# A change to a kernel

A Trainium2 kernel in raw Bass. Each change is traced through the code before it is run; then its result is given, and at the end why.

## The inputs

From the reference program:

~~~python
D_MODEL = 1024
BATCH = 1
SEQ = 256
DEPTH = 2
HEAD_DIM = 64
N_HEADS = D_MODEL // HEAD_DIM
MIX_WIDTH = N_HEADS * HEAD_DIM
N_MIXERS = 3
Q_BLOCK = 128
ROPE_THETA = 10000.0
EPS = 1e-6
NEG_INF = -1e30
BIG = 1e30
SCALE = HEAD_DIM ** -0.5
NSA_KV_HEADS = 4
NSA_CMP_LEN = 32
NSA_CMP_STRIDE = 16
NSA_SLC_LEN = 64
NSA_TOPK = 16
NSA_WINDOW = 512
NSA_Q_BLOCK = 64
A_IN = MIX_WIDTH + 6 * NSA_KV_HEADS * HEAD_DIM + 3 * N_HEADS + MIX_WIDTH
SWA_KV_HEADS = 2
SWA_WINDOW = 128
B_IN = MIX_WIDTH + 2 * SWA_KV_HEADS * HEAD_DIM + MIX_WIDTH
C_IN = 3 * MIX_WIDTH + N_HEADS + MIX_WIDTH
DEPTH_2 = 1
CHUNK = 64
N_META = 16
QBLK = 128
SB_HEADS = 8
SB_HEAD_DIM = D_MODEL // SB_HEADS
DF_HEADS = 8
DF_HEAD_DIM = D_MODEL // (2 * DF_HEADS)
SB_W = SB_HEADS * SB_HEAD_DIM
DF_QK_W = DF_HEADS * 2 * DF_HEAD_DIM
DF_V_W = DF_HEADS * 2 * DF_HEAD_DIM
IN_W = 3 * SB_W + 2 * DF_QK_W + DF_V_W
D_FF = -(-(8 * D_MODEL) // (3 * 256)) * 256
_drawn_inputs = setup_inputs
def setup_inputs(seed=0):
    out = dict(first_inputs(seed))
    for name, value in second_inputs(seed + 1).items():
        if name != "x":
            out[name + "_2"] = value
    return out
def setup_inputs(seed=0):
    import zlib
    import numpy as np
    out = dict(_drawn_inputs(seed))
    spreads = {}
    factors = {'norm_gains': 6.056,
     'a_q_gain': 8.0,
     'a_k_gain': 8.0,
     'a_cmp_pos': 3.177,
     'b_q_gain': 8.0,
     'b_k_gain': 8.0,
     'b_sinks': 64.0,
     'b_gate_2': 22.488,
     'lam_q1_2': 24.248,
     'subln_g_2': 71.064,
     'meta_2': 8.0,
     'norm_mix_g_2': 8.0,
     'w_gate_2': 4.451,
     'lam_k1_2': 7.657,
     'lam_q2_2': 8.0,
     'lam_k2_2': 8.0,
     'w_br_sb_2': 5.866,
     'norm_ffn_g_2': 8.0,
     'w_ffn_gate_2': 3.647,
     'w_ffn_up_2': 3.422,
     'w_ffn_down_2': 3.42}
    for name, (base, spread) in spreads.items():
        noise = np.random.default_rng([zlib.crc32(name.encode()), seed]).standard_normal(out[name].shape)
        drawn = base * np.exp(spread * noise) if base else spread * noise
        out[name] = jnp.asarray(drawn.astype(out[name].dtype))
    for name, factor in factors.items():
        out[name] = (out[name] * factor).astype(out[name].dtype)
    return out
~~~

## The kernel

This version passes the check below. Parts that the changes do not touch are left out, as marked.

~~~python
from contextlib import ExitStack
import numpy as np
import concourse.bass as bass
from concourse import mybir
F = mybir.dt.float32
R = mybir.dt.float32r
B16 = mybir.dt.bfloat16
I32 = mybir.dt.int32
ACT = mybir.ActivationFunctionType
ALU = mybir.AluOpType
X = mybir.AxisListType.X
P = 128
D = 1024
T = 256
# ... lines 15 to 17 left out
EPS = 1e-6
# ... lines 19 to 21 left out
D_FF = 2816
FFP = D_FF // 256
CMP = 15
RAW = 3
RING = 4
SLOT = 1024
# ... lines 28 to 30 left out
C_ID, C_CB, C_CM, C_BM, C_IF, C_END = 0, 128, 160, 192, 200, 232
# ... lines 32 to 37 left out
    for tt in range(2):
# ... lines 39 to 66 left out
        for half in range(2):
# ... lines 68 to 70 left out
        for half in range(2):
# ... lines 72 to 118 left out
def program(nc, io, out):
    chunks, first, NSUB = weight_plan(io)
# ... lines 121 to 125 left out
    with ExitStack() as ctx:
# ... lines 127 to 129 left out
        w_hi = sb("w_hi", [P, RING, SLOT], R)
        w_lo = sb("w_lo", [P, RING, SLOT], R)
# ... lines 132 to 138 left out
        xres = sb("xres", [P, 2, D])
        xn = sb("xn", [P, 2 * D])
        tmp = sb("tmp", [P, 1792])
        cst = sb("cst", [P, C_END])
# ... lines 143 to 150 left out
        ps = [pairs[i // 2][:, i % 2, :] for i in range(8)]
        S = {}
# ... lines 153 to 189 left out
        pc = ar[:, 1024:1536]
# ... lines 191 to 203 left out
        fin_g = ar[:, 11776:12800]
        fin_y = ar[:, 0:2048].rearrange("p (t n) -> p t n", t=2)
# ... lines 206 to 229 left out
        osd = sm[:, 672:720]
# ... lines 231 to 241 left out
        gain_row = tmp[:, 0:D]
        gain_in = ar[0:1, 4096:4096 + D]
# ... lines 244 to 254 left out
        ringed = [s for s in range(NSUB) if s not in AHEAD]
        ring_at = {s: k for k, s in enumerate(ringed)}
# ... lines 257 to 260 left out
        def split(ring, s):
            _, a, b = rawsub(s)
            if s in AHEAD:
                i = AHEAD.index(s) % 2
                t = (o2_hi if ring is w_hi else o2_lo)[:, 4 * i:4 * i + 4, :].rearrange("p a n -> p (a n)")
                return t[:, 0:a * b].rearrange("p (a b) -> p a b", a=a)
            if s == first["a_gl"]:
                lo = 0 if ring is w_hi else 48
                return w_hi[:, ring_at[s] % RING, 0:2 * a * b].rearrange("p (a b) -> p a b", a=a)[:, :, lo:lo + b]
            return ring[:, ring_at[s] % RING, 0:a * b].rearrange("p (a b) -> p a b", a=a)
# ... lines 271 to 278 left out
        def bc(ap, shape, at):
            return ap.unsqueeze(at).broadcast_to(shape)
        ctx.enter_context(nc.allow_low_precision(reason="float32r halves of exact splits"))
        block = ctx.enter_context(nc.Block())
        JOBS = [(qt, (a, a + 1), brs) for a in range(0, NH, 2) for qt, brs in ((1, (0,)), (1, (1,)), (0, (0, 1)))]
        JQ = 6
        LAG = 3
        J4 = 4
# ... lines 287 to 292 stand in the diff
            return 3 + min(max(j + 1, 0), 5 if j >= len(WIDE) else 4)
        def score_bank(j):
            return ps[2 + j % 2 if j < J4 else (j - J4) % 4]
        def score_banks(j):
# ... lines 297 to 304 left out
        def pt_wide(j, u):
            return NJ - NJ // 3 + 2 * j + u + 1
# ... lines 307 to 313 left out
        def _(sp):
            xd = io["x"].rearrange("b (t p) d -> p (b t) d", p=P)
            sp.dma_start(xres[:, 0, :], xd[:, 0, :]).then_inc(S["ld_x0"], 16)
            def rows(dst, src):
                sp.dma_start(dst, src).then_inc(S["ld_rows"], 16)
            def weights(n):
                view, a, b, subs, how, s0 = chunks[n]
                if n >= RAW:
                    sp.wait_ge(S["lo_ready"], chunks[n - RAW][5] + chunks[n - RAW][3])
                    if n - RAW in META_CHUNKS:
                        sp.wait_ge(S["raw_meta"], META_CHUNKS.index(n - RAW) + 1)
                sp.dma_start(raw[:, n % RAW, 0:a * b].rearrange("p (a b) -> p a b", a=a), view).then_inc(S[f"raw{n % RAW}"], 16)
            first_view = chunks[0][0]
            sp.dma_start(raw[:, 0, 0:SLOT].rearrange("p (a b) -> p a b", a=2), first_view[:, 0:2]).then_inc(S["raw_first"], 16)
            sp.dma_start(raw[:, 0, SLOT:2 * SLOT].rearrange("p (a b) -> p a b", a=2), first_view[:, 2:4]).then_inc(S["raw0"], 16)
            sp.dma_start(xres[:, 1, :], xd[:, 1, :]).then_inc(S["ld_x1"], 16)
            weights(1)
            for i, v in enumerate((io["a_q_gain"], None, io["b_q_gain"], io["b_k_gain"])):
                if v is None:
                    sp.dma_start(gb[:, 1:4, :], io["a_k_gain"].partition_broadcast(P)[:, 0]).then_inc(S["ld_gb"], 16)
                else:
                    j = (0, 0, 4, 5)[i]
                    sp.dma_start(gb[:, j, :], v.partition_broadcast(P)[:, 0]).then_inc(S["ld_gb"], 16)
# ... lines 337 to 340 left out
            sp.dma_start(ar[:, 0:G_END], io["c_stage"]).then_inc(S["ld_stage"], 16)
            sp.dma_start(sink, io["b_sinks"].partition_broadcast(P)[:, 0]).then_inc(S["ld_misc"], 16)
            sp.dma_start(sub_g[:, :], io["subln_g"].partition_broadcast(P)[:, 0]).then_inc(S["ld_misc"], 16)
            sp.dma_start(w2, io["a_cmp_w2"].rearrange("o k a n -> (o k a) n")).then_inc(S["ld_w2"], 16)
            for n in range(3, 5):
                weights(n)
            sp.wait_ge(S["n_tr"], 4)
            w1d = io["a_cmp_w1"].rearrange("o k (l p) n -> p (o k) l n", p=P)
            for k in range(2):
                sp.dma_start(w1[:, k], w1d[:, k]).then_inc(S["ld_w1"], 16)
            for n in range(5, len(chunks)):
                if n == 23:
                    sp.wait_ge(S["ot_lo"], 4)
                    sp.dma_start(meta_in, io["meta"]).then_inc(S["ld_meta"], 16)
                    for i, k in enumerate(("lam_q1", "lam_k1", "lam_q2", "lam_k2")):
                        sp.dma_start(lamv[:, i, :], io[k].partition_broadcast(P)[:, 0]).then_inc(S["ld_misc"], 16)
                weights(n)
                if n == len(chunks) - 20:
# ... lines 359 to 367 stand in the diff
            mm = nc.tensor.matmul
            def weights_ready(s):
                pe.wait_ge(S["hi_ready"], s + 1)
                pe.wait_ge(S["lo_ready"], s + 1)
            def three(o, lh, ll, rh, rl, start, stop):
                mm(o, lh, rh, start=start, stop=False)
                mm(o, lh, rl, start=False, stop=False)
                return mm(o, ll, rh, start=False, stop=stop)
            def meta_in_columns(s0, panel, half, o):
                for i in range(4):
                    kt = 4 * half + i
                    w = rawsub(s0 + 4 * panel + 2 * half + i // 2)[0]
                    for g in range(4):
                        last = mm(o[MP * g:MP * g + MP, 0:P], meta_keys(kt), w[:, i % 2, P * g:P * g + P], start=kt == 0, stop=kt == KT - 1)
# ... lines 382 to 387 left out
            def tm_half(s, j, kt, xh_, xl_, banks, width=512, k_first=0, k_last=KT - 1, free=None):
                wh, wl = split(w_hi, s), split(w_lo, s)
                for i, (lh, ll) in enumerate(zip(xh_(kt), xl_(kt))):
# ... lines 391 to 393 left out
                    last = three(o, lh, ll, wh[:, j, :], wl[:, j, :], kt == k_first, kt == k_last)
                return last
            def tm_panel(name_s, xh_, xl_, banks, width=512, rows=2, first_q=0, last_q=None):
                for q in range(first_q, KT // rows if last_q is None else last_q):
# ... lines 398 to 401 left out
                    last.then_inc(S["sub_used"], 1)
            def fm_tile(s, rhs_h, rhs_l, o):
                weights_ready(s)
                wh, wl = split(w_hi, s), split(w_lo, s)
                for kt in range(KT):
                    last = three(o, wh[:, kt, :], wl[:, kt, :], rhs_h(kt), rhs_l(kt), kt == 0, kt == KT - 1)
                last.then_inc(S["sub_used"], 1)
            def wide_tile(s, both, rhs_h, o):
                weights_ready(s)
                wh, wl = split(w_hi, s), split(w_lo, s)
                for kt in range(KT):
                    last = mm(o, wh[:, kt, :], both(kt), start=kt == 0, stop=kt == KT - 1, skip_group_check=True)
                    if kt < KT - 1:
                        mm(o[:, 0:T], wl[:, kt, :], rhs_h(kt), start=False, stop=False, skip_group_check=True)
                    if kt == KT - 2:
                        mm(o[:, 0:T], wl[:, kt + 1, :], rhs_h(kt + 1), start=False, stop=False, skip_group_check=True)
                last.then_inc(S["sub_used"], 1)
# ... lines 419 to 431 left out
            def first_panel(n, name_s, banks, meta=None):
                x_ = [hx(h_hi), hx(h_lo)]
                def rows(q, i):
                    s = name_s + q
                    wh, wl = split(w_hi, s), split(w_lo, s)
# ... lines 437 to 452 left out
                for q in range(4):
                    if q % 2 == 0:
                        pe.wait_ge(S["n_lo"], 4 * n + 2 + q // 2 + 1)
                    rows(q, 1).then_inc(S["sub_used"], 1)
# ... lines 457 to 474 left out
            def attention(z0):
# ... lines 476 to 503 left out
                def compressed_weights():
                    pe.wait_ge(S["cm_p"], 1)
                    sem, count = pt_done(3)
                    pe.wait_ge(S[sem], count)
                    for j in range(4):
                        last = nc.tensor.transpose(ps[5][:, P * j:P * j + P], pc[:, P * j:P * j + P], ident)
                    last.then_inc(S["cm_pt"], 1)
# ... lines 511 to 640 left out
            def out_projection(n, ready, base, step, s0, x, hi_lo):
# ... lines 642 to 655 left out
                def rows(q, tt):
                    s = s0 + 4 + q
                    wh, wl = split(w_hi, s), split(w_lo, s)
# ... lines 659 to 752 left out
            wh, wl = split(w_hi, za + 5), split(w_lo, za + 5)
# ... lines 754 to 1010 left out
            a_hi = o2_hi[:, :, :].rearrange("p a n -> p (a n)").rearrange("p (i f n) -> p i f n", i=4, f=2)
            a_lo = o2_lo[:, :, :].rearrange("p a n -> p (a n)").rearrange("p (i f n) -> p i f n", i=4, f=2)
# ... lines 1013 to 1020 left out
            def down(p, s):
                pe.wait_ge(S["f_lo"], max(p + 1, 2))
                for f in range(2):
                    weights_ready(s + f)
                    wh, wl = split(w_hi, s + f), split(w_lo, s + f)
                    for tt in range(2):
# ... lines 1027 to 1033 stand in the diff
                    if p == 2 and up:
                        act_transposes()
                    elif p == 2:
                        pe.wait_ge(S["f_g"], 2)
# ... lines 1038 to 1041 left out
                        s += 1
                for q in range(0 if p == 2 else p - 1, p):
                    down(q, s)
                    s += 2
# ... lines 1046 to 1059 stand in the diff
            A = nc.scalar.activation
            def split_hi_to(n):
                while nxt[0] < min(n, NSUB):
                    s = nxt[0]
# ... lines 1064 to 1068 left out
                    if slot_free(s):
                        act.wait_ge(S["sub_used"], slot_free(s))
                    nc.scalar.copy(split(w_hi, s), rawsub(s)[0]).then_inc(S["hi_ready"], 1)
                    nxt[0] += 1
            def norm_stats(n, tt, half):
                if n:
                    act.wait_ge(S["x_new"], 4 * n - 4 + 2 * tt + half + 1)
                elif half == 0:
                    act.wait_ge(S[f"ld_x{tt}"], 16)
                junk = ps[2 * half + tt if n else 6 * tt + half]
                A(junk[:, :], xres[:, tt, 512 * half:512 * half + 512], ACT.Square, scale=float(D) ** -0.5, accum_out=st_ss[:, n, tt, half:half + 1])\
# ... lines 1080 to 1095 left out
            def head_item(done, bank, nq, v_dst, v_src, nth, free_need):
                act.wait_ge(S["sub_used"], done)
# ... lines 1098 to 1105 left out
                A(tmp[:, 1024:1024 + nq], ps[bank][:, 0:nq], ACT.Square).then_inc(S["rp_act"], 1)
# ... lines 1107 to 1114 left out
            def q_hi(e, tt, half):
                act.wait_ge(S["tq_ps"], e + 1)
                b = tbank(0, e)[:, :].rearrange("p (a n) -> p a n", a=4)
                for u, (lo, inc) in enumerate(((0, "act"), (64, "tq_hi"))):
# ... lines 1119 to 1127 left out
            def z_tanh(phase, z0, f):
                act.wait_ge(S["sub_used"], z0 + f + 1)
                A(zs[:, f, :], z_bank(phase, f)[:, 0:T], ACT.Tanh, scale=0.5).then_inc(S["z_t"], 1)
# ... lines 1131 to 1135 left out
            def attention(z0):
                for j in range(NJ + LAG + 2):
                    if 1 <= j <= 2:
                        z_tanh(0, z0, 5 + j)
                    v = j - LAG
                    if 0 <= v < NJ and v % 3 != 2:
# ... lines 1142 to 1145 left out
                        nc.scalar.copy(xn[:, 512 * k:512 * k + 512], ps[4 + v % 2][:, :]).then_inc(S["pt_sb"], 1)
                    if j < NJ:
# ... lines 1148 to 1154 left out
                        for i in range(4 // (qt + 1)):
                            A(t[:, w * i:w * i + w], b[:, w * i:w * i + w], ACT.Exp, bias=nmax[:, c + i:c + i + 1], accum_out=sums[:, c + i:c + i + 1])\
                                .then_inc(S["p_exp" if i == 4 // (qt + 1) - 1 else "act"], 1)
                    if j == 1:
                        act.wait_ge(S["cm_sub"], 1)
                        A(pc, pc, ACT.Exp).then_inc(S["cm_exp"], 1)
                    q = quad_at(j)
                    if q is not None:
                        output_hi(0, q)
                    split_hi_to(z0 + z_done(j) + RING)
# ... lines 1165 to 1171 stand in the diff
                    v = j - LAGW
                    if 0 <= v < n:
                        for u in range(2):
                            act.wait_ge(S["pt_ps"], NJ + 2 * v + u + 1)
# ... lines 1176 to 1181 stand in the diff
                        nb = 4 // (qt + 1)
                        act.wait_ge(S["s_max"], NJ + j + 1)
                        if j >= 3:
                            act.wait_ge(S["pt_ps"], NJ + 2 * j - 4)
                        c = 8 * (j % 4)
                        b, t = score_banks(j), p_buf[j % 3]
                        A(facs[:, 32 + c:32 + c + 2 * nb], facs[:, 32 + c:32 + c + 2 * nb], ACT.Exp).then_inc(S["act"], 1)
                        for u in range(2):
                            for i in range(nb):
                                r = c + nb * u + i
                                A(t[:, 512 * u + w * i:512 * u + w * i + w], b[:, u, w * i:w * i + w], ACT.Exp, bias=nmax[:, r:r + 1],
                                  accum_out=sums[:, r:r + 1]).then_inc(S["p_exp" if i == nb - 1 else "act"], 1)
                    if j == 0:
                        z_tanh(1, z0, 3)
# ... lines 1196 to 1199 left out
                    split_hi_to(z0 + z_done_wide(j) + RING)
# ... lines 1201 to 1208 left out
            act.dma_start(cst[:, :], io["c_keep"]).then_inc(S["ld_cst"], 16)
            act.wait_ge(S["conv"], 2)
            A(sm[:, 0:1], sm[:, 540:541], ACT.Sin).then_inc(S["act"], 1)
# ... lines 1212 to 1219 left out
            A(tmp[:, 0:128], tmp[:, 128:256], ACT.Sin).then_inc(S["staged"], 1)
# ... lines 1221 to 1240 left out
            act.wait_ge(S["sub_used"], first["a_gl"] + 1)
# ... lines 1242 to 1248 left out
            A(sm[:, 48:144], sm[:, 48:144], ACT.Tanh, scale=0.5).then_inc(S["gl_t"], 1)
# ... lines 1250 to 1252 left out
            A(xg, xg, ACT.Tanh, scale=0.7978845608028654).then_inc(S["cm_t"], 1)
# ... lines 1254 to 1275 left out
            A(ar[0:META, 4096:5120], meta_in, ACT.Square, accum_out=m_st[:, 0:1]).then_inc(S["m_sq"], 1)
# ... lines 1277 to 1293 left out
            for j in range(2):
                split_hi_to(first["sv"] + 4 * j + 4 + RING - 1)
                act.wait_ge(S["sub_used"], first["sv"] + 4 * j + 4)
# ... lines 1297 to 1300 left out
            for f in range(8):
                split_hi_to(first["sq"] + f + RING)
                act.wait_ge(S["sub_used"], first["sq"] + f + 1)
                A(sqT[:, f, :], ps[f % 4][:, 0:T], ACT.Copy, scale=float(P) ** -0.5).then_inc(S["fm_act"], 1)
            def z_exp(quad, hh):
# ... lines 1306 to 1309 left out
                A(l, ps[ZB[hh]][:, 0:l.shape[-1]], ACT.Abs).then_inc(S["zb_abs"], 1)
                act.wait_ge(S["zb_abs"], 2 * (5 * quad + hh) + 1)
                A(l, l, ACT.Exp, scale=-1.0).then_inc(S["zb_abs"], 1)
            def z_logs(quad):
                act.wait_ge(S["zb_abs"], 10 * quad + 10)
                for hh in range(5):
                    A(zb_log(hh), zb_log(hh), ACT.Ln, bias=1.0).then_inc(S["zb_ln"], 1)
# ... lines 1317 to 1320 left out
            def z_weights(quad, hh):
                act.wait_ge(S["zb_la"], 5 * quad + hh + 1)
                a = xn[:, 384 * hh:384 * hh + (384 if hh < 4 else T)]
                A(a, a, ACT.Exp).then_inc(S["zb_a"], 1)
# ... lines 1325 to 1383 left out
            A(lam[:, 2:4], lam[:, 0:2], ACT.Exp).then_inc(S["lam"], 1)
            def df_squares(h):
                act.wait_ge(S["d_o"], h + 1)
                for tt in range(2):
# ... lines 1388 to 1390 left out
                    A(xn[:, 1280:1280 + P], odf[:, tt, P * h:P * h + P], ACT.Square, accum_out=osd[:, n:n + 1]).then_inc(S["odn_sq"], 1)
            for u in range(16):
# ... lines 1393 to 1398 left out
                A(t[:, 0:160], b[:, 0:160], ACT.Exp, bias=nmax[:, 2 * u:2 * u + 1], accum_out=sums[:, 2 * u:2 * u + 1]).then_inc(S["act"], 1)
                A(t[:, 160:448], b[:, 160:448], ACT.Exp, bias=nmax[:, 2 * u + 1:2 * u + 2], accum_out=sums[:, 2 * u + 1:2 * u + 2]).then_inc(S["d_p"], 1)
                split_hi_to(first["gate"] + u + RING)
                act.wait_ge(S["sub_used"], first["gate"] + u + 1)
                if u == 0:
                    act.wait_ge(S["pool"], 1)
                A(gth[:, u, :], ps[u % 2][:, 0:T], ACT.Tanh, scale=0.5, bias=hbias[:, u:u + 1]).then_inc(S["gt_t"], 1)
# ... lines 1406 to 1421 left out
            a_hi = o2_hi[:, :, :].rearrange("p a n -> p (a n)")
            split_hi_to(s + 7)
            act.wait_ge(S["sub_used"], s + 4)
            for tt in range(2):
                A(ffa[:, tt, :], ps[tt][:, :], ACT.Tanh, scale=0.5).then_inc(S["f_t"], 1)
                split_hi_to(s + 8 + tt)
            s += 8
            for p in range(2, FFP):
                split_hi_to(s + 1 + RING)
                act.wait_ge(S["sub_used"], s + 2)
# ... lines 1432 to 1435 left out
                A(ffa[:, p % 2, :], tmp[:, 0:512], ACT.Tanh, scale=0.5).then_inc(S["f_t"], 1)
                if p == 2:
                    for half in range(2):
                        act.wait_ge(S["f_tr"], half + 1)
                        nc.scalar.copy(a_hi[:, 512 * half:512 * half + 512], ps[4 + half][:, :]).then_inc(S["f_hi"], 1)
                split_hi_to(s + 3 + RING)
                act.wait_ge(S["sub_used"], s + 4)
                nc.scalar.copy(tmp[:, 512:1024].rearrange("p (f n) -> p f n", f=2), pairs[1][:, :, T:2 * T]).then_inc(S["f_c"], 1)
                act.wait_ge(S["f_a"], 2 * p + 2)
                act.wait_ge(S["sub_used"], s + 6 if p == 2 else s)
                nc.scalar.copy(a_hi[:, 512 * (p % 2):512 * (p % 2) + 512], ffa[:, 2 + p % 2, :]).then_inc(S["f_hi"], 1)
# ... lines 1447 to 1463 stand in the diff
            nxt = [0]
            chain = [0]
            def link(ins):
                chain[0] += 1
                ins.then_inc(S["dve"], 1)
                dve.wait_ge(S["dve"], chain[0])
            def split_lo_to(n):
                while nxt[0] < min(n, NSUB):
                    s = nxt[0]
                    dve.wait_ge(S["hi_ready"], s + 1)
                    if slot_free(s):
                        dve.wait_ge(S["sub_used"], slot_free(s))
                    V.tensor_tensor(split(w_lo, s), rawsub(s)[0], split(w_hi, s).bitcast(F), ALU.subtract).then_inc(S["lo_ready"], 1)
# ... lines 1477 to 1483 left out
            def norm_sum(n, tt):
                c = 2 * n + tt
                dve.wait_ge(S["n_sq"], 4 * n + 2 * tt + 2)
                V.tensor_scalar(st_var[:, c:c + 1], st_ss[:, n, tt, 0:1], st_ss[:, n, tt, 1:2], EPS, ALU.add, ALU.add).then_inc(S["n_ss"], 1)
            def norm_apply(n, tt):
# ... lines 1489 to 1496 left out
                for half in range(2):
                    a = 512 * half
                    gain = gain_row[:, a:a + 512] if n else ps[2 + half][:, :]
                    V.scalar_tensor_tensor(out=xn[:, D * tt + a:D * tt + a + 512], in0=xres[:, tt, a:a + 512], scalar=st_rs[:, c:c + 1],
                                           in1=gain, op0=ALU.mult, op1=ALU.mult).then_inc(S["n_xn"], 1)
            def rope_item(i, done_act, bank, heads, tab, tt, out, norm_i):
                w = heads * HD
                dve.wait_ge(S["rp_act"], done_act)
                if norm_i is not None:
# ... lines 1506 to 1508 left out
                    V.tensor_scalar(rp_va[:, 0:heads], rp_ss[:, 0:heads], 1.0 / HD, EPS, ALU.mult, ALU.add).then_inc(S["rp_sum"], 1)
# ... lines 1510 to 1513 left out
                V.tensor_tensor(t1, b, bc(C, [P, heads, HD], 1), ALU.mult).then_inc(S["dve"], 1)
                V.tensor_tensor(t2[:, :, 0:32], b[:, :, 32:64], bc(Sn[:, 0:32], [P, heads, 32], 1), ALU.mult).then_inc(S["dve"], 1)
                V.tensor_tensor(t2[:, :, 32:64], b[:, :, 0:32], bc(Sn[:, 32:64], [P, heads, 32], 1), ALU.mult).then_inc(S["rp_free"], 1)
# ... lines 1517 to 1540 left out
            def meta_tokens():
                dve.wait_ge(S["m_ps"], 1)
                V.tensor_tensor(mt, ps[5][:, 0:P].rearrange("p (a n) -> p a n", a=KT), bc(gcol[:, 0:8], [P, KT, META], 2), ALU.mult).then_inc(S["m_mt"], 1)
            def meta_halves():
# ... lines 1545 to 1547 left out
                link(V.tensor_copy(keys[0], bc(mt, [P, KT, 2, META], 2)))
                V.tensor_tensor(keys[1], bc(mt, [P, KT, 2, META], 2), keys[0].bitcast(F), ALU.subtract).then_inc(S["m_h"], 1)
                V.tensor_copy(rows[:, :, 0:META], mt).then_inc(S["m_h"], 1)
                V.memset(rows[:, :, META:MP], 0.0).then_inc(S["m_h"], 1)
            def z_gate(phase, f):
                dve.wait_ge(S["z_t"], 8 * phase + f + 1)
                V.scalar_tensor_tensor(out=zs[:, f, :], in0=zs[:, f, :], scalar=1.0, in1=z_bank(phase, f)[:, 0:T], op0=ALU.add, op1=ALU.mult)\
                    .then_inc(S["z_free"], 1)
# ... lines 1556 to 1565 left out
            def attention(z0):
# ... lines 1567 to 1572 left out
                def factors(j):
                    qt, heads, brs = JOBS[j]
                    nb, c = 4 // (qt + 1), 4 * (j % 8)
                    dve.wait_ge(S["p_exp"], j + 1)
                    f, sm_ = facs[:, c:c + nb], sums[:, c:c + nb]
                    h = heads[0]
                    link(V.reciprocal(f, sm_))
                    fv = f.rearrange("p (h b) -> p h b", b=len(brs))
                    V.tensor_tensor(fv, fv, gate[:, qt, 1 + brs[0]:2 + brs[-1], h:h + 2].rearrange("p b h -> p h b"), ALU.mult).then_inc(S["p_fac"], 1)
                pcv = pc.rearrange("p (h c) -> p h c", c=16)
                def compressed_sums():
                    dve.wait_ge(S["cm_s"], 1)
                    for qt in range(2):
                        hi_s, lo_s = (ps[4 + qt][:, :].rearrange("p (h i c) -> p h i c", h=NH, i=2)[:, :, i] for i in range(2))
                        o = pc[:, T * qt:T * qt + T].rearrange("p (h c) -> p h c", c=16)
                        link(V.tensor_tensor(o, hi_s, bc(cst[:, C_CB + 16 * qt:C_CB + 16 * qt + 16], [P, 16, 16], 1), ALU.add))
                        link(V.tensor_tensor(o, o, lo_s, ALU.add))
# ... lines 1590 to 1614 stand in the diff
                    v = j - LAG
                    if 0 <= v < NJ and v % 3 == 2:
                        dve.wait_ge(S["pt_ps"], v + 1)
                        if v >= 4:
                            dve.wait_ge(S["pv"], v - 3)
                        V.tensor_copy(xn[:, 512 * (v % 4):512 * (v % 4) + 512], ps[4 + v % 2][:, :]).then_inc(S["pt_dve"], 1)
# ... lines 1621 to 1629 left out
                    split_lo_to(z0 + z_done(j - 1) + RING)
            def wide_attention(z0):
                n = len(WIDE)
                def maxima(j):
                    qt, heads = WIDE[j]
                    nb, c = 4 // (qt + 1), 8 * (j % 4)
                    dve.wait_ge(S["s_ready"], NJ + j + 1)
# ... lines 1637 to 1643 left out
                def factors(j):
                    qt, heads = WIDE[j]
                    nb, c = 4 // (qt + 1), 8 * (j % 4)
                    dve.wait_ge(S["p_exp"], NJ + 2 * j + 2)
                    f, sm_ = facs[:, c:c + 2 * nb], sums[:, c:c + 2 * nb]
                    link(V.tensor_tensor(f, facs[:, 32 + c:32 + c + 2 * nb], sm_, ALU.add))
                    V.reciprocal(f, f).then_inc(S["p_fac"], 1)
# ... lines 1651 to 1660 stand in the diff
                    if j == 0:
                        z_gate(1, 3)
                        for i in range(2):
                            q_lo_wide(4 + i, i, 1)
# ... lines 1665 to 1672 left out
                    for q in quads_after(j - LAGW - 1):
                        dve.wait_ge(S["pv"], NJ + j - LAGW)
                        gated(q)
                    split_lo_to(z0 + z_done_wide(j - 1) + RING)
# ... lines 1677 to 1682 left out
            def residual(n, s0, tt, half):
                if tt == 0:
                    dve.wait_ge(S["o_ps"], 2 * n - 2 + half + 1)
                else:
                    dve.wait_ge(S["sub_used"], s0 + 6 + 2 * half)
                xx = xres[:, tt, 512 * half:512 * half + 512]
                V.scalar_tensor_tensor(out=xx, in0=ps[2 * half + tt][:, :], scalar=0.5, in1=xx, op0=ALU.mult, op1=ALU.add)\
                    .then_inc(S["x_new"], 1)
# ... lines 1691 to 1797 left out
            V.tensor_copy(vrep, bc(hidT[64:P], [64, 4, 4, 16], 2)).then_inc(S["cm_hid"], 1)
# ... lines 1799 to 1981 left out
            def df_variance(h):
                dve.wait_ge(S["odn_sq"], 2 * h + 2)
                V.tensor_scalar(osd[:, 16 + 2 * h:18 + 2 * h], osd[:, 2 * h:2 * h + 2], 1.0 / P, EPS, ALU.mult, ALU.add).then_inc(S["odn_var"], 1)
# ... lines 1985 to 1994 left out
            for h in range(10):
                if h >= 8:
                    split_lo_to(first["br_sb"] + h - 5)
                if h < 8:
# ... lines 1999 to 2015 left out
                    V.tensor_scalar(xn[:, 1408 + T * (h % 2):1408 + T * (h % 2) + T].rearrange("p (a r n) -> p a r n", a=2, n=META),
                                    bc(metas, [P, 2, 8, META], 2), 1.0, None, ALU.mult).then_inc(S["d_w"], 1)
                if 1 <= h <= 8:
# ... lines 2019 to 2022 left out
                    V.tensor_copy(xn[:, 640 * (v % 2):640 * (v % 2) + 384], ps[4][:, 0:384]).then_inc(S["d_wt"], 1)
                    V.tensor_copy(xn[:, 640 * (v % 2) + 384:640 * (v % 2) + 640], ps[5][:, 0:T]).then_inc(S["d_wt"], 1)
# ... lines 2025 to 2032 left out
            def br_sb_gated(f):
                dve.wait_ge(S["sub_used"], first["br_sb"] + f + 1)
# ... lines 2035 to 2050 left out
            for f in range(10):
                if f < 8:
                    split_lo_to(first["br_df"] + f + RING)
                    dve.wait_ge(S["sub_used"], first["br_df"] + f + 1)
# ... lines 2055 to 2062 left out
            a_hi = o2_hi[:, :, :].rearrange("p a n -> p (a n)")
            a_lo = o2_lo[:, :, :].rearrange("p a n -> p (a n)")
# ... lines 2065 to 2070 left out
            dve.wait_ge(S["sub_used"], s + 8)
# ... lines 2072 to 2079 left out
            for p in range(2, FFP):
# ... lines 2081 to 2086 left out
                if p == 2:
                    for half in range(2):
                        dve.wait_ge(S["f_hi"], half + 1)
                        V.tensor_tensor(a_lo[:, 512 * half:512 * half + 512], ps[4 + half][:, :], a_hi[:, 512 * half:512 * half + 512].bitcast(F),
# ... lines 2091 to 2096 left out
                V.tensor_tensor(ffa[:, 2 + p % 2, :], ffa[:, p % 2, :], tmp[:, 512:1024], ALU.mult).then_inc(S["f_a"], 1)
                dve.wait_ge(S["f_hi"], p + 1)
                V.tensor_tensor(a_lo[:, 512 * (p % 2):512 * (p % 2) + 512], ffa[:, 2 + p % 2, :], a_hi[:, 512 * (p % 2):512 * (p % 2) + 512].bitcast(F),
                                ALU.subtract).then_inc(S["f_lo"], 1)
# ... lines 2101 to 2121 stand in the diff
            def rstd(dst, var, wait, count, done):
                pool.wait_ge(S[wait], count)
                n = var.shape[-1]
                G.tensor_tensor(dst, var, mhalf[0:var.shape[0], 0:n], ALU.pow).then_inc(S[done], 1)
            def norm_rstd(n, tt):
                c = 2 * n + tt
                if tt and n == 0:
                    pool.wait_ge(S["n_sq"], 4 * n + 4)
                    G.tensor_scalar(st_var[:, c:c + 1], st_ss[:, n, tt, 0:1], st_ss[:, n, tt, 1:2], EPS, ALU.add, ALU.add).then_inc(S["n_ss"], 1)
                pool.wait_ge(S["n_ss"], c + 1)
                G.tensor_tensor(st_rs[:, c:c + 1], st_var[:, c:c + 1], mhalf[:, 0:1], ALU.pow).then_inc(S["n_rstd"], 1)
            def head_rstd(i, heads, out):
# ... lines 2134 to 2138 left out
                r = bc(rp_rs[:, 0:heads], [P, heads, HD], 2) if out.shape[-2] != 2 else \
                    bc(bc(rp_rs[:, 0:heads], [P, heads, 2], 2), [P, heads, 2, HD], 3)
                G.tensor_tensor(out, out, r, ALU.mult).then_inc(S["rp_out"], 1)
            def weigh():
                for j, (qt, heads, brs) in enumerate(JOBS):
# ... lines 2144 to 2146 left out
                    G.tensor_tensor(t, t, bc(facs[:, c:c + nb], [P, nb, P * (qt + 1)], 2), ALU.mult).then_inc(S["p_ready"], 1)
            def weigh_wide():
                for j, (qt, heads) in enumerate(WIDE):
                    nb, c = 4 // (qt + 1), 8 * (j % 4)
                    pool.wait_ge(S["p_fac"], NJ + j + 1)
                    for u in range(2):
                        t = p_buf[j % 3][:, 512 * u:512 * u + 512].rearrange("p (r n) -> p r n", r=nb)
                        G.tensor_tensor(t, t, bc(facs[:, c + nb * u:c + nb * u + nb], [P, nb, P * (qt + 1)], 2), ALU.mult).then_inc(S["p_ready"], 1)
# ... lines 2155 to 2207 left out
def kernel(**inputs):
# ... lines 2209 to 2214 left out
    for name, source in _INS.items():
# ... lines 2216 to 2219 left out
        io[name] = nc.dram_tensor(f"in_{name}", a.shape, _mybir.dt.from_np(a.dtype), kind="ExternalInput").ap()
    for name, a in zip(("c_keep", "c_stage"), shape_constants()):
        arrays[f"in_{name}"] = a
        io[name] = nc.dram_tensor(f"in_{name}", a.shape, _mybir.dt.from_np(a.dtype), kind="ExternalInput").ap()
# ... lines 2224 to 2227 left out
~~~

## The check

Each version is built for the chip and then run in the instruction-level simulator with its race detector on. The run must end, and the outputs must be finite and agree with the reference within bounds. A version can fail by a data race, a semaphore race, a deadlock, NaN or inf, wrong values, a read of memory that it has not written, or a refusal by the build. The simulator fills memory that was never written with NaN and refuses most reads of bytes that still belong to an earlier tile.

## Change 1, to the kernel above

~~~diff
--- before.py
+++ after.py
@@ -287,6 +287,11 @@
         NJ = len(JOBS)
         WIDE = [(qt, tuple(range(b, b + n))) for a in range(0, NH, 8) for qt, b, n in ((1, a, 4), (1, a + 4, 4), (0, a, 8))]
         LAGW = 2
+        FINAL = ((0, 0, 512), (0, 512, 512), (1, 0, 512), (1, 512, 256), (1, 768, 256))
+        CUT = (512, 384)
+        def final_bank(i):
+            tt, a, w = FINAL[i]
+            return ps[4 + 2 * tt + a // 512][:, :] if i < 3 else ps[i - 3][:, 0:w]
         def z_done(j):
             return 5 + min(max(j - 7, 0) // 3, 3)
         def z_done_wide(j):
@@ -359,9 +364,9 @@
                     sp.wait_ge(S["d_pv"], 8)
                     sp.dma_start(fin_g, io["norm_final_g"].partition_broadcast(P)).then_inc(S["ld_fin"], 16)
             outd = out.rearrange("b (t p) d -> p (b t) d", p=P)
-            for tt in range(2):
+            for tt, cut in enumerate(CUT):
                 sp.wait_ge(S["fin"], tt + 1)
-                sp.dma_start(outd[:, tt, 512:D], fin_y[:, tt, 512:D]).then_inc(S["stored"], 16)
+                sp.dma_start(outd[:, tt, cut:D], fin_y[:, tt, cut:D]).then_inc(S["stored"], 16)
             sp.wait_ge(S["stored"], 64)
         @block.tensor
         def _(pe):
@@ -1027,7 +1032,8 @@
                         for half in range(2):
                             lh, ll = (t[:, p % 2, f, P * tt:P * tt + P] for t in (a_hi, a_lo))
                             last = three(ps[4 + 2 * tt + half][:, :], lh, ll, wh[:, 0, 512 * half:512 * half + 512],
-                                         wl[:, 0, 512 * half:512 * half + 512], p == 0 and f == 0, False)
+                                         wl[:, 0, 512 * half:512 * half + 512], p == 0 and f == 0,
+                                         tt == 1 and half == 1 and p == FFP - 2 and f == 1)
                     last.then_inc(S["sub_used"], 1)
             for p in range(2, FFP):
                 for up in range(2):
@@ -1046,14 +1052,13 @@
             pe.wait_ge(S["f_lo"], FFP)
             weights_ready(s)
             weights_ready(s + 1)
-            for tt in range(2):
-                for half in range(2):
-                    for f in range(2):
-                        lh, ll = (t[:, (FFP - 1) % 2, f, P * tt:P * tt + P] for t in (a_hi, a_lo))
-                        wh, wl = split(w_hi, s + f), split(w_lo, s + f)
-                        last = three(ps[4 + 2 * tt + half][:, :], lh, ll, wh[:, 0, 512 * half:512 * half + 512],
-                                     wl[:, 0, 512 * half:512 * half + 512], False, f == 1)
-                    last.then_inc(S["fin_ps"], 1)
+            for i, (tt, a, w) in enumerate(FINAL):
+                o = final_bank(i)
+                for f in range(2):
+                    lh, ll = (t[:, (FFP - 1) % 2, f, P * tt:P * tt + P] for t in (a_hi, a_lo))
+                    wh, wl = split(w_hi, s + f), split(w_lo, s + f)
+                    last = three(o, lh, ll, wh[:, 0, a:a + w], wl[:, 0, a:a + w], i >= 3 and f == 0, f == 1)
+                last.then_inc(S["fin_ps"], 1)
         @block.scalar
         def _(act):
             nxt = [0]
@@ -1165,7 +1170,7 @@
             def wide_attention(z0):
                 n = len(WIDE)
                 for j in range(n + LAGW + 3):
-                    if 1 <= j < 4:
+                    if 1 <= j < 3:
                         z_tanh(1, z0, 3 + j)
                     if j == n:
                         z_tanh(1, z0, 7)
@@ -1176,6 +1181,8 @@
                             if v >= 2 and u == 0:
                                 act.wait_ge(S["pv"], NJ + v - 1)
                             nc.scalar.copy(xn[:, 1024 * (v % 2) + 512 * u:1024 * (v % 2) + 512 * u + 512], ps[4 + u]).then_inc(S["pt_sb"], 1)
+                    if j == 2:
+                        z_tanh(1, z0, 6)
                     if j < n:
                         qt, heads = WIDE[j]
                         w = P * (qt + 1)
@@ -1447,17 +1454,16 @@
                 s += 8 if p == 2 else 6
             split_hi_to(NSUB)
             outd = out.rearrange("b (t p) d -> p (b t) d", p=P)
-            for tt in range(2):
-                for half in range(2):
-                    act.wait_ge(S["x_new"], 13 + 2 * tt + half)
-                    A(xn[:, D * tt + 512 * half:D * tt + 512 * half + 512], xres[:, tt, 512 * half:512 * half + 512], ACT.Square, scale=float(D) ** -0.5,
-                      accum_out=osd[:, 44 + 2 * tt + half:45 + 2 * tt + half]).then_inc(S["fin_sq"], 1)
-            for tt in range(2):
+            for i, (tt, a, w) in enumerate(FINAL):
+                act.wait_ge(S["x_new"], 13 + i)
+                A(xn[:, D * tt + a:D * tt + a + w], xres[:, tt, a:a + w], ACT.Square, scale=float(D) ** -0.5,
+                  accum_out=osd[:, 36 + i:37 + i]).then_inc(S["fin_sq"], 1)
+            for tt, cut in enumerate(CUT):
                 act.wait_ge(S["fin_x"], 2 * tt + 1)
                 act.wait_ge(S["fin_rstd"], tt + 1)
-                A(fin_y[:, tt, 0:512], fin_y[:, tt, 0:512], ACT.Copy, scale=osd[:, 34 + tt:35 + tt]).then_inc(S["fin_a"], 1)
+                A(fin_y[:, tt, 0:cut], fin_y[:, tt, 0:cut], ACT.Copy, scale=osd[:, 34 + tt:35 + tt]).then_inc(S["fin_a"], 1)
                 act.wait_ge(S["fin_a"], tt + 1)
-                act.dma_start(outd[:, tt, 0:512], fin_y[:, tt, 0:512]).then_inc(S["stored"], 16)
+                act.dma_start(outd[:, tt, 0:cut], fin_y[:, tt, 0:cut]).then_inc(S["stored"], 16)
         @block.vector
         def _(dve):
             V = nc.vector
@@ -1590,25 +1596,38 @@
                 def compressed_shift():
                     link(V.tensor_reduce(cmx, pcv, X, ALU.max))
                     V.tensor_tensor(pcv, pcv, bc(cmx, [P, 32, 16], 2), ALU.subtract).then_inc(S["cm_sub"], 1)
-                def compressed_factors():
+                def compressed_totals():
                     dve.wait_ge(S["cm_exp"], 1)
                     link(V.tensor_reduce(csum, pcv, X, ALU.add))
+                def compressed_factors():
                     link(V.reciprocal(cf0, csum))
                     link(V.tensor_tensor(cf0.rearrange("p (t h) -> p t h", t=2), cf0.rearrange("p (t h) -> p t h", t=2), gate[:, :, 0, :], ALU.mult))
+                def compressed_mask(qt):
+                    o = pc[:, T * qt:T * qt + T].rearrange("p (h c) -> p h c", c=16)
+                    link(V.tensor_tensor(o, o, bc(cst[:, C_CM + 16 * qt:C_CM + 16 * qt + 16], [P, 16, 16], 1), ALU.mult))
                 def compressed_weights():
-                    for qt in range(2):
-                        link(V.tensor_tensor(pc[:, T * qt:T * qt + T].rearrange("p (h c) -> p h c", c=16), pc[:, T * qt:T * qt + T].rearrange("p (h c) -> p h c", c=16),
-                                             bc(cst[:, C_CM + 16 * qt:C_CM + 16 * qt + 16], [P, 16, 16], 1), ALU.mult))
                     V.tensor_tensor(pcv, pcv, bc(cf0, [P, 32, 16], 2), ALU.mult).then_inc(S["cm_p"], 1)
                 for j in range(NJ + LAG + 3):
+                    if j == 2:
+                        factors(1)
                     if j < NJ:
                         maxima(j)
-                    if 1 <= j <= NJ:
+                    if 1 <= j <= NJ and j != 2:
                         factors(j - 1)
                     if 1 <= j <= 2:
                         z_gate(0, 5 + j)
-                    if j < 4:
-                        (compressed_sums, compressed_shift, compressed_factors, compressed_weights)[j]()
+                    if j == 0:
+                        compressed_sums()
+                    elif j == 1:
+                        compressed_shift()
+                    elif j == 3:
+                        compressed_totals()
+                    elif j == 4:
+                        compressed_factors()
+                        compressed_mask(0)
+                    elif j == 5:
+                        compressed_mask(1)
+                        compressed_weights()
                     if j == 7:
                         dve.wait_ge(S["cm_pt"], 1)
                         V.tensor_copy(pcT, ps[5][:, :]).then_inc(S["cm_ptsb"], 1)
@@ -1651,10 +1670,13 @@
                 for j in range(n + LAGW + 3):
                     if 4 <= j <= n:
                         factors(j - 1)
+                    if j == 3:
+                        z_gate(1, 6)
                     if j < n:
                         maxima(j)
                     if 1 <= j < 4:
                         factors(j - 1)
+                    if 1 <= j < 3:
                         z_gate(1, 3 + j)
                     if j == n:
                         z_gate(1, 7)
@@ -2101,21 +2123,27 @@
                 s += 8 if p == 2 else 6
             split_lo_to(NSUB)
             dve.wait_ge(S["ld_fin"], 16)
-            for tt in range(2):
-                for half in range(2):
-                    a = 512 * half
-                    xx = xres[:, tt, a:a + 512]
-                    dve.wait_ge(S["fin_ps"], 2 * tt + half + 1)
-                    V.scalar_tensor_tensor(out=xx, in0=ps[4 + 2 * tt + half][:, :], scalar=0.5, in1=xx, op0=ALU.mult, op1=ALU.add).then_inc(S["x_new"], 1)
-                    dve.wait_ge(S["x_new"], 13 + 2 * tt + half)
-                    V.tensor_tensor(fin_y[:, tt, a:a + 512], xx, fin_g[:, a:a + 512], ALU.mult).then_inc(S["fin_x"], 1)
-                dve.wait_ge(S["fin_sq"], 2 * tt + 2)
-                V.tensor_scalar(osd[:, 32 + tt:33 + tt], osd[:, 44 + 2 * tt:45 + 2 * tt], osd[:, 45 + 2 * tt:46 + 2 * tt], EPS, ALU.add, ALU.add)\
-                    .then_inc(S["fin_sum"], 1)
-            for tt in range(2):
+            dve.wait_ge(S["sub_used"], NSUB - 2)
+            link(V.scalar_tensor_tensor(out=xres[:, 1, 512:D], in0=ps[7][:, :], scalar=0.5, in1=xres[:, 1, 512:D], op0=ALU.mult, op1=ALU.add))
+            for i, (tt, a, w) in enumerate(FINAL):
+                if i == 4:
+                    dve.wait_ge(S["fin_sq"], 4)
+                    link(V.tensor_scalar(osd[:, 42:43], osd[:, 38:39], osd[:, 39:40], EPS, ALU.add, ALU.add))
+                xx = xres[:, tt, a:a + w]
+                dve.wait_ge(S["fin_ps"], i + 1)
+                V.scalar_tensor_tensor(out=xx, in0=final_bank(i), scalar=0.5, in1=xx, op0=ALU.mult, op1=ALU.add)\
+                    .then_inc(S["x_new"], 1)
+                dve.wait_ge(S["x_new"], 13 + i)
+                V.tensor_tensor(fin_y[:, tt, a:a + w], xx, fin_g[:, a:a + w], ALU.mult).then_inc(S["fin_x"], 1)
+                if i == 1:
+                    dve.wait_ge(S["fin_sq"], 2)
+                    V.tensor_scalar(osd[:, 32:33], osd[:, 36:37], osd[:, 37:38], EPS, ALU.add, ALU.add).then_inc(S["fin_sum"], 1)
+            dve.wait_ge(S["fin_sq"], 5)
+            V.tensor_scalar(osd[:, 33:34], osd[:, 40:41], osd[:, 42:43], None, ALU.add).then_inc(S["fin_sum"], 1)
+            for tt, cut in enumerate(CUT):
                 dve.wait_ge(S["fin_rstd"], tt + 1)
-                dve.wait_ge(S["fin_x"], 2 * tt + 2)
-                V.tensor_scalar(fin_y[:, tt, 512:D], fin_y[:, tt, 512:D], osd[:, 34 + tt:35 + tt], None, ALU.mult).then_inc(S["fin"], 1)
+                dve.wait_ge(S["fin_x"], 3 * tt + 2)
+                V.tensor_scalar(fin_y[:, tt, cut:D], fin_y[:, tt, cut:D], osd[:, 34 + tt:35 + tt], None, ALU.mult).then_inc(S["fin"], 1)
         @block.gpsimd
         def _(pool):
             G = nc.gpsimd
~~~

### Trace

1. The hunks in order.
 - Constants: `FINAL` holds five pieces, `CUT` is (512, 384), and `final_bank` gives ps[4], ps[5], ps[6], ps[0][:, 0:256], ps[1][:, 0:256].
 - SP: the final stores use `cut:D`.
 - PE `down`: ps[7] gets a stop flag at p = 9, f = 1.
 - PE final products: five groups, five `fin_ps` increments.
 - ACT `wide_attention`: `z_tanh(1, z0, 6)` moves from the head of j = 3 to j = 2, after the copies.
 - ACT final: five squares into osd[36..40], scaling and store at `0:cut`.
 - DVE `attention`: the compressed steps are spread over j = 0, 1, 3, 4, 5; `factors(1)` goes ahead of `maxima(2)`.
 - DVE `wide_attention`: `z_gate(1, 6)` goes ahead of `maxima(3)`.
 - DVE final: ps[7] is folded in early, then five pieces; sums use osd[32], [33], [42].

2. Pieces. (0,0,512), (0,512,512), (1,0,512), (1,512,256), (1,768,256) cover both rows of 1024 columns once. The bank index for i = 0, 1, 2 is 4+0+0, 4+0+1, 4+2+0. Bank 7 receives none of the last products, so its content must be added separately. The line `link(V.scalar_tensor_tensor(out=xres[:, 1, 512:D], in0=ps[7]...` does so with factor 0.5. Pieces 3 and 4 then add 0.5 times only the p = 10 part. The sum is the same.

3. Stop of ps[7]. FFP = 11. The loop `for p in range(2, FFP)` ends with p = 10 and `range(p - 1, p)` gives `down(9)`. FFP − 2 = 9, so the flag falls on that bank's last matmul. Banks 4, 5 and 6 stay open and stop in the final loop at f = 1.

4. Is ps[7] complete when DVE reads it? DVE waits `sub_used` ≥ NSUB − 2. Other waits use absolute indices (`s + 4`), and per p the code advances 8 for p = 2 and 6 later; two subs remain after `down(9)`, and the final loop increments only `fin_ps`. So NSUB − 2 is reached exactly at the last matmul of `down(9)`. The Trainium skill's TensorE page states that matmuls complete in program order, so that increment covers every write to ps[7]. PE afterwards touches 4, 5, 6, 0, 1 only. The DVE wait cannot block itself: `down(9)` needs f_lo 10 and split weights, and DVE has already issued all of both.

5. Can ps[0] and ps[1] still be read by the gate/up stage? PE passes `pe.wait_ge(S["f_lo"], FFP)` first. The eleventh f_lo comes from `a_lo` at p = 10, which waits `f_hi` ≥ 11; that ACT copy waits `f_a` ≥ 22, and DVE's product consumed both tmp halves. All gate and up bank values of p = 10 feed that product, so the reads are done. Some bank reads sit in left-out lines, but they feed this printed chain. Piece 3 opens with `i >= 3 and f == 0`, which overwrites and resets the bits. Both pieces use different banks, so DVE's read of ps[0] at fin_ps ≥ 4 runs beside writes to ps[1] only. The output is [P, 256], the moving slice is 256 wide: legal.

6. Final DVE counts. `x_new` holds 12 after three residual rounds; piece i makes 13+i, and ACT waits 13+i. DVE waits the same value before `fin_x`, so its own read after write is closed. The ps[7] write and piece 3 overlap in xres; `link` waits between them. While ACT squares 512:768, DVE writes 768:1024, disjoint.

7. Sums. ACT writes osd[36], [37] for row 0 and [38], [39], [40] for row 1. DVE at i = 1 waits fin_sq 2, sums 36+37+EPS to 32. At i = 4 it waits fin_sq 4, whose trigger x_new 16 was issued at i = 3; no cycle. osd[42] = 38+39+EPS, linked. After fin_sq 5, osd[33] = 40+42. EPS enters once per row. Columns stay within the 48 of `osd`. Do older users of 36..42 remain? Differential squares and variances occupy 0..31; they belong to the attention tail, which precedes the DVE-produced `x_new` values on which ACT waits. The pool's pow lines are left out and only need osd[32..35].

8. Scaling. ACT row 1 waits fin_x 3, which is piece (1,0,512), and touches 0:384. DVE waits 3·1+2 = 5 and touches 384:1024, all written by pieces 2, 3, 4. Row 0: 1 and 2, cut 512. The in-place ranges are disjoint. SP waits fin tt+1, ACT fin_a tt+1; four stores give 64 in `stored`.

9. Narrow attention. `factors` runs for 0 at j = 1, 1 at j = 2 ahead, 2..23 later: once each, in order. Does `factors(1)` before `maxima(2)` make a cycle? It waits p_exp 2, from ACT j = 1, which needs s_max(1) and the z tile at z0+7. ACT already required that tile before `exp(1)`. s_max(2) serves exp(2), which stands later on ACT. PE's third score bank is ps[2], released by job 0. No printed edge returns to `maxima(2)`.

10. Compressed chain. j = 0 sums, 1 shift, 3 totals after cm_exp, 4 reciprocal, gate and mask of half 0, 5 mask of half 1 and product. Totals still precede masking; each step but the last is linked. cm_p now comes at DVE j = 5. PE's `compressed_weights` also waits `pt_done(3)`, the copy of v = 3 made by ACT at j = 6, so it could never stand before that point. Up to cm_p, DVE j = 5 needs only scores 5 and exp 4. DVE's cm_pt wait at j = 7 comes after cm_p. The addresses of csum and cf0 are left out; their lives lengthen by one to two trips.

11. Wide attention, the riskiest move. ACT at j = 2 now waits sub_used z0+7 before exp(2). `z_done_wide(3)` = 7, so PE makes that tile by trip 3. What might PE need first? Scores(3) use heads 8..11; the q halves for them are handled at j = 0 (`q_lo_wide(4 + i, i, 1)`). Their bank needs an older job's exp, at most exp(1) with two pairs. Transposes of v = 1 need factors(1), at DVE j = 2, and ps[4], ps[5] freed by the v = 0 copies, which ACT issues just before the moved call. A bank shared with tile 5 needs z_gate(1, 5), DVE j = 2, whose tanh is at the head of ACT j = 2. Weights: ACT j = 1 splits to z0+9, DVE j = 1 to z0+8, covering z0+6. PE's own order is left out; nothing printed makes tile 6 need exp(2).

12. DVE `z_gate(1, 6)` at j = 3 waits z_t 15, supplied by ACT j = 2. The tanh order 3, 4, 5, 6, 7 and gate order are unchanged. It waits on neither maxima(3) nor factors(2).

13. Weighing. The final arithmetic, counts and banks close. The remaining risk is a wait cycle at the moved z tile, against which the v = 0 copies preceding `if j == 2` stand, and an unseen alias of csum or cf0. The forecast is a pass.

Verdict before the run: it passes the check (chance of passing: 85 in 100).

### Result

The version passed the check. It also gave the right result on a Trainium2 chip.

## Why change 1 passed

A near version failed with a data race:

~~~text
PsumBankConflict: PSUM bank conflict (core 0): DVE READ(banks3) and the earlier PE WRITE(banks3) both use PSUM bank 7, partitions 0-31, and nothing orders them: the earlier instruction is PE instruction #4849 and engine DVE is only synchronized with PE instructions through #4843.
Prior Instruction I-5995 :  PE Matmult out=[dt.float32@banks3_set+768:[[1024, 128], [1, 256]]] in=[dt.float32r@w_hi_set+2816:[[4096, 128], [1, 256]], dt.float32r@o2_set+2432:[[4096, 128], [1, 128]]] start_tensor_calc=False stop_tensor_calc=True tile_size=(128, 128) tile_position=(0, 0)  update:S[fin_ps]++1
[cut]
~~~

From that version to this one (the hunks that bear on the fault; 2 others are left out):

~~~diff
--- before.py
+++ after.py
@@ -290,4 +290,7 @@
         FINAL = ((0, 0, 512), (0, 512, 512), (1, 0, 512), (1, 512, 256), (1, 768, 256))
         CUT = (512, 384)
+        def final_bank(i):
+            tt, a, w = FINAL[i]
+            return ps[4 + 2 * tt + a // 512][:, :] if i < 3 else ps[i - 3][:, 0:w]
         def z_done(j):
             return 5 + min(max(j - 7, 0) // 3, 3)
@@ -1049,9 +1053,10 @@
             weights_ready(s)
             weights_ready(s + 1)
-            for tt, a, w in FINAL:
+            for i, (tt, a, w) in enumerate(FINAL):
+                o = final_bank(i)
                 for f in range(2):
                     lh, ll = (t[:, (FFP - 1) % 2, f, P * tt:P * tt + P] for t in (a_hi, a_lo))
                     wh, wl = split(w_hi, s + f), split(w_lo, s + f)
-                    last = three(ps[4 + 2 * tt + a // 512][:, a % 512:a % 512 + w], lh, ll, wh[:, 0, a:a + w], wl[:, 0, a:a + w], False, f == 1, a % 512 > 0)
+                    last = three(o, lh, ll, wh[:, 0, a:a + w], wl[:, 0, a:a + w], i >= 3 and f == 0, f == 1)
                 last.then_inc(S["fin_ps"], 1)
         @block.scalar
@@ -2119,4 +2124,6 @@
             split_lo_to(NSUB)
             dve.wait_ge(S["ld_fin"], 16)
+            dve.wait_ge(S["sub_used"], NSUB - 2)
+            link(V.scalar_tensor_tensor(out=xres[:, 1, 512:D], in0=ps[7][:, :], scalar=0.5, in1=xres[:, 1, 512:D], op0=ALU.mult, op1=ALU.add))
             for i, (tt, a, w) in enumerate(FINAL):
                 if i == 4:
@@ -2125,5 +2132,5 @@
                 xx = xres[:, tt, a:a + w]
                 dve.wait_ge(S["fin_ps"], i + 1)
-                V.scalar_tensor_tensor(out=xx, in0=ps[4 + 2 * tt + a // 512][:, a % 512:a % 512 + w], scalar=0.5, in1=xx, op0=ALU.mult, op1=ALU.add)\
+                V.scalar_tensor_tensor(out=xx, in0=final_bank(i), scalar=0.5, in1=xx, op0=ALU.mult, op1=ALU.add)\
                     .then_inc(S["x_new"], 1)
                 dve.wait_ge(S["x_new"], 13 + i)
~~~

The easiest break is the split of ps[7]'s last product into two 256-column pieces. DVE reads piece 3 once `fin_ps` reaches 4, while PE may already be writing piece 4.

Here `final_bank` puts those pieces in ps[0] and ps[1]. The bank DVE reads is therefore never the one PE is writing. ps[7] is read earlier, after `dve.wait_ge(S["sub_used"], NSUB - 2)`, and PE writes nothing to it after `down(9)`.

The near version kept both pieces in ps[7], at columns `a % 512:a % 512 + w`. The PE write in the message sits at `banks3_set+768`, columns 256 to 511 of bank 7, with `fin_ps` attached: piece 4. One piece is six matmuls, and #4849 minus #4843 is six. The read is thus likely piece 3's, synchronized only through piece 3's last matmul. The message does not print the reading line.

The columns were disjoint, yet the skill's PSUM page counts conflicts by bank and 32-partition quadrant, not by address. That rule and the message agree. Reuse of ps[0] and ps[1] is safe because `pe.wait_ge(S["f_lo"], FFP)` follows the last gate and up products through `f_a` and `f_hi`.

The trace in hindsight. The forecast was right. Step 5 decided it, with step 4: the read of ps[0] runs beside writes to ps[1] only, and ps[7] is complete at NSUB - 2. Step 9 is false in "the z tile at z0+7": at j = 1 ACT calls `z_tanh(0, z0, 6)`, which waits for the count z0 + 7, so the tile is z0 + 6. Its conclusion stands. Step 10 is false in "each step but the last is linked": the subtraction in `compressed_shift` is not linked either, and is ordered through `cm_sub` and `cm_exp`. It is also false in "their lives lengthen by one to two trips": `cf0` still spans one trip, now j = 4 to 5 instead of 2 to 3, and only `csum` lives longer, by one trip. Steps 10 and 11 rested partly on left-out lines: `pt_done`, the addresses of `csum` and `cf0`, the body of `score_banks` and PE's wide order. The pass shows no deadlock from the moved z tile and no detected clash of those columns in that run.

To carry over. When a PSUM result is cut into column pieces so that one engine can read early, check that the piece being read and the piece being written lie in different banks. Disjoint columns of one bank do not separate them.
